# Layer-0 down-projection tail, the first four RPA value slabs, and the last layer norm: order of splits, roots and merges across ACT, Pool and DVE

A Trainium2 kernel in raw Bass, reviewed for correctness before it was run.

## The reference

~~~python
import math
import jax, jax.numpy as jnp
from jax import lax
import numpy as np
D_MODEL = 1024
BATCH = 1
SEQ = 512
DEPTH = 2
CHUNK = 64
N_MIXERS = 3
DEEPNORM_ALPHA = (2 * DEPTH) ** 0.25
DEEPNORM_BETA = (8 * DEPTH) ** -0.25
LN_EPS = 1e-5
RMS_EPS = 1e-6
NEG_INF = -1e30
GLA_HEADS = 4
GLA_DK = D_MODEL // 2 // GLA_HEADS
GLA_DV = D_MODEL // GLA_HEADS
GLA_GATE_RANK = 16
GLA_TAU = 16.0
GLA_HK = GLA_HEADS * GLA_DK
GLA_HV = GLA_HEADS * GLA_DV
RPA_HEADS = 16
RPA_HEAD_DIM = D_MODEL // RPA_HEADS
RPA_LEFT_CHUNKS = 8
RPA_BAND = (RPA_LEFT_CHUNKS + 1) * CHUNK
RPA_MAX_REL = 128
MLA_HEADS = 8
MLA_NOPE = 128
MLA_ROPE = 64
MLA_V = 128
MLA_Q_RANK = 384
MLA_KV_RANK = 256
MLA_QK = MLA_NOPE + MLA_ROPE
ROPE_BASE = 10000.0
Q_BLOCK = 128
FFN_HIDDEN = -(-8 * D_MODEL // (3 * 256)) * 256
N_GLA = len(range(0, DEPTH, N_MIXERS))
N_RPA = len(range(1, DEPTH, N_MIXERS))
N_MLA = len(range(2, DEPTH, N_MIXERS))
kernel_name = "hybrid_gla_chunkrel_mla_deepnorm"
def layer_norm(x, g, b):
    xf = x.astype(jnp.float32)
    mu = jnp.mean(xf, -1, keepdims=True)
    var = jnp.mean(jnp.square(xf - mu), -1, keepdims=True)
    y = (xf - mu) * lax.rsqrt(var + LN_EPS)
    return (y * g.astype(jnp.float32) + b.astype(jnp.float32)).astype(x.dtype)
def rms_norm(x, g):
    xf = x.astype(jnp.float32)
    y = xf * lax.rsqrt(jnp.mean(jnp.square(xf), -1, keepdims=True) + RMS_EPS)
    return (y * g.astype(jnp.float32)).astype(x.dtype)
def gla_mixer(x, w_in, w_gate_up, b_gate, norm_g, w_out):
    B, S, _ = x.shape
    nc = S // CHUNK
    f32 = jnp.float32
    q, k, v, r, g_low = jnp.split(
        x @ w_in, [GLA_HK, 2 * GLA_HK, 2 * GLA_HK + GLA_HV, 2 * GLA_HK + 2 * GLA_HV], axis=-1)
    log_a = jax.nn.log_sigmoid((g_low @ w_gate_up + b_gate).astype(f32)) / GLA_TAU
    def to_chunks(t, d):
        return t.astype(f32).reshape(B, nc, CHUNK, GLA_HEADS, d).transpose(0, 3, 1, 2, 4)
    q = to_chunks(q, GLA_DK) * (GLA_DK ** -0.5)
    k = to_chunks(k, GLA_DK)
    v = to_chunks(v, GLA_DV)
    cum = jnp.cumsum(to_chunks(log_a, GLA_DK), axis=3)
    total = cum[:, :, :, -1:, :]
    q_dec = q * jnp.exp(cum)
    k_inv = k * jnp.exp(-cum)
    k_end = k * jnp.exp(total - cum)
    causal = jnp.tril(jnp.ones((CHUNK, CHUNK), dtype=bool))
    a = jnp.where(causal, jnp.einsum('bhcid,bhcjd->bhcij', q_dec, k_inv), 0.0)
    o_intra = jnp.einsum('bhcij,bhcjv->bhciv', a, v)
    decay = jnp.swapaxes(jnp.exp(total), -1, -2)
    def step(state, inp):
        qd, ke, vc, dc = inp
        o = jnp.einsum('bhid,bhdv->bhiv', qd, state)
        state = state * dc + jnp.einsum('bhjd,bhjv->bhdv', ke, vc)
        return state, o
    state0 = jnp.zeros((B, GLA_HEADS, GLA_DK, GLA_DV), f32)
    xs = (jnp.moveaxis(q_dec, 2, 0), jnp.moveaxis(k_end, 2, 0),
          jnp.moveaxis(v, 2, 0), jnp.moveaxis(decay, 2, 0))
    _, o_inter = lax.scan(step, state0, xs)
    o = o_intra + jnp.moveaxis(o_inter, 0, 2)
    o = o.transpose(0, 2, 3, 1, 4).reshape(B, S, GLA_HEADS, GLA_DV)
    mu = jnp.mean(o, -1, keepdims=True)
    var = jnp.mean(jnp.square(o - mu), -1, keepdims=True)
    o = ((o - mu) * lax.rsqrt(var + LN_EPS)).reshape(B, S, GLA_HV) * norm_g.astype(f32)
    y = jax.nn.silu(r.astype(f32)) * o
    return y.astype(x.dtype) @ w_out
def rpa_mixer(x, w_in, rel_bias, w_out):
    B, S, _ = x.shape
    nc = S // CHUNK
    pad = RPA_LEFT_CHUNKS * CHUNK
    q, k, v = jnp.split(x @ w_in, 3, axis=-1)
    q = q.reshape(B, nc, CHUNK, RPA_HEADS, RPA_HEAD_DIM) * (RPA_HEAD_DIM ** -0.5)
    padw = ((0, 0), (pad, 0), (0, 0), (0, 0))
    k = jnp.pad(k.reshape(B, S, RPA_HEADS, RPA_HEAD_DIM), padw)
    v = jnp.pad(v.reshape(B, S, RPA_HEADS, RPA_HEAD_DIM), padw)
    band_pos = jnp.arange(RPA_BAND)
    rel = jnp.clip(pad + jnp.arange(CHUNK)[:, None] - band_pos[None, :],
                   -RPA_MAX_REL, RPA_MAX_REL) + RPA_MAX_REL
    bias = rel_bias[:, rel].astype(jnp.float32)
    def one_chunk(c):
        q_c = lax.dynamic_index_in_dim(q, c, axis=1, keepdims=False)
        k_c = lax.dynamic_slice_in_dim(k, c * CHUNK, RPA_BAND, axis=1)
        v_c = lax.dynamic_slice_in_dim(v, c * CHUNK, RPA_BAND, axis=1)
        s = jnp.einsum('bihd,bjhd->bhij', q_c, k_c).astype(jnp.float32) + bias
        valid = (c * CHUNK - pad + band_pos) >= 0
        p = jax.nn.softmax(jnp.where(valid, s, NEG_INF), axis=-1)
        return jnp.einsum('bhij,bjhd->bihd', p.astype(v_c.dtype), v_c)
    o = lax.map(one_chunk, jnp.arange(nc))
    o = o.transpose(1, 0, 2, 3, 4).reshape(B, S, RPA_HEADS * RPA_HEAD_DIM)
    return o @ w_out
def rope_tables(S):
    inv = ROPE_BASE ** (-jnp.arange(0, MLA_ROPE, 2, dtype=jnp.float32) / MLA_ROPE)
    ang = jnp.arange(S, dtype=jnp.float32)[:, None] * inv[None, :]
    return jnp.cos(ang), jnp.sin(ang)
def apply_rope(t, cos, sin):
    extra = t.ndim - 3
    c = cos.reshape(cos.shape[0], *([1] * extra), cos.shape[1])
    s = sin.reshape(sin.shape[0], *([1] * extra), sin.shape[1])
    t1, t2 = jnp.split(t.astype(jnp.float32), 2, axis=-1)
    return jnp.concatenate([t1 * c - t2 * s, t1 * s + t2 * c], -1).astype(t.dtype)
def mla_mixer(x, w_in, q_norm_g, kv_norm_g, w_uq, w_ukv, w_out):
    B, S, _ = x.shape
    c_q, c_kv, k_rope = jnp.split(x @ w_in, [MLA_Q_RANK, MLA_Q_RANK + MLA_KV_RANK], axis=-1)
    q = (rms_norm(c_q, q_norm_g) @ w_uq).reshape(B, S, MLA_HEADS, MLA_QK)
    kv = (rms_norm(c_kv, kv_norm_g) @ w_ukv).reshape(B, S, MLA_HEADS, MLA_NOPE + MLA_V)
    q_nope, q_rope = jnp.split(q, [MLA_NOPE], axis=-1)
    k_nope, v = jnp.split(kv, [MLA_NOPE], axis=-1)
    cos, sin = rope_tables(S)
    q_rope = apply_rope(q_rope, cos, sin)
    k_rope = apply_rope(k_rope, cos, sin)
    scale = MLA_QK ** -0.5
    nqb = S // Q_BLOCK
    qn_b = jnp.moveaxis((q_nope * scale).reshape(B, nqb, Q_BLOCK, MLA_HEADS, MLA_NOPE), 1, 0)
    qr_b = jnp.moveaxis((q_rope * scale).reshape(B, nqb, Q_BLOCK, MLA_HEADS, MLA_ROPE), 1, 0)
    k_chunk = jnp.arange(S) // CHUNK
    def one_block(args):
        qn, qr, i = args
        s = (jnp.einsum('bqhd,bkhd->bhqk', qn, k_nope)
             + jnp.einsum('bqhr,bkr->bhqk', qr, k_rope)).astype(jnp.float32)
        q_chunk = (i * Q_BLOCK + jnp.arange(Q_BLOCK)) // CHUNK
        mask = k_chunk[None, :] <= q_chunk[:, None]
        p = jax.nn.softmax(jnp.where(mask, s, NEG_INF), axis=-1)
        return jnp.einsum('bhqk,bkhd->bqhd', p.astype(v.dtype), v)
    o = lax.map(one_block, (qn_b, qr_b, jnp.arange(nqb)))
    o = jnp.moveaxis(o, 0, 1).reshape(B, S, MLA_HEADS * MLA_V)
    return o @ w_out
def swiglu(x, w_in, w_out):
    gate, up = jnp.split(x @ w_in, 2, axis=-1)
    return (jax.nn.silu(gate) * up) @ w_out
def _w(k, shape, fan_in, scale=1.0):
    return jax.random.normal(k, shape, jnp.float32) * (scale * fan_in ** -0.5)
def setup_inputs(seed: int = 0) -> dict:
    key = jax.random.key(seed)
    ks = jax.random.split(key, 20)
    D = D_MODEL
    gla_cols = 2 * GLA_HK + 2 * GLA_HV + GLA_GATE_RANK
    mla_cols = MLA_Q_RANK + MLA_KV_RANK + MLA_ROPE
    return {
        "x": jax.random.normal(ks[0], (BATCH, SEQ, D), jnp.float32),
        "gla_w_in": _w(ks[1], (N_GLA, D, gla_cols), D),
        "gla_w_gate_up": _w(ks[2], (N_GLA, GLA_GATE_RANK, GLA_HK), GLA_GATE_RANK),
        "gla_b_gate": 0.1 * jax.random.normal(ks[3], (N_GLA, GLA_HK), jnp.float32),
        "gla_norm_g": 1.0 + 0.02 * jax.random.normal(ks[4], (N_GLA, GLA_HV), jnp.float32),
        "gla_w_out": _w(ks[5], (N_GLA, GLA_HV, D), GLA_HV, DEEPNORM_BETA),
        "rpa_w_in": _w(ks[6], (N_RPA, D, 3 * D), D),
        "rpa_rel_bias": 0.5 * jax.random.normal(ks[7], (N_RPA, RPA_HEADS, 2 * RPA_MAX_REL + 1), jnp.float32),
        "rpa_w_out": _w(ks[8], (N_RPA, D, D), D, DEEPNORM_BETA),
        "mla_w_in": _w(ks[9], (N_MLA, D, mla_cols), D),
        "mla_q_norm_g": 1.0 + 0.02 * jax.random.normal(ks[10], (N_MLA, MLA_Q_RANK), jnp.float32),
        "mla_kv_norm_g": 1.0 + 0.02 * jax.random.normal(ks[11], (N_MLA, MLA_KV_RANK), jnp.float32),
        "mla_w_uq": _w(ks[12], (N_MLA, MLA_Q_RANK, MLA_HEADS * MLA_QK), MLA_Q_RANK),
        "mla_w_ukv": _w(ks[13], (N_MLA, MLA_KV_RANK, MLA_HEADS * (MLA_NOPE + MLA_V)), MLA_KV_RANK),
        "mla_w_out": _w(ks[14], (N_MLA, MLA_HEADS * MLA_V, D), MLA_HEADS * MLA_V, DEEPNORM_BETA),
        "ffn_w_in": _w(ks[15], (DEPTH, D, 2 * FFN_HIDDEN), D),
        "ffn_w_out": _w(ks[16], (DEPTH, FFN_HIDDEN, D), FFN_HIDDEN, DEEPNORM_BETA),
        "ln_g": 1.0 + 0.02 * jax.random.normal(ks[17], (DEPTH, 2, D), jnp.float32),
        "ln_b": 0.02 * jax.random.normal(ks[18], (DEPTH, 2, D), jnp.float32),
    }
def reference(x, gla_w_in, gla_w_gate_up, gla_b_gate, gla_norm_g, gla_w_out,
              rpa_w_in, rpa_rel_bias, rpa_w_out,
              mla_w_in, mla_q_norm_g, mla_kv_norm_g, mla_w_uq, mla_w_ukv, mla_w_out,
              ffn_w_in, ffn_w_out, ln_g, ln_b):
    h = x
    for i in range(DEPTH):
        m, j = i % N_MIXERS, i // N_MIXERS
        if m == 0:
            y = gla_mixer(h, gla_w_in[j], gla_w_gate_up[j], gla_b_gate[j], gla_norm_g[j], gla_w_out[j])
        elif m == 1:
            y = rpa_mixer(h, rpa_w_in[j], rpa_rel_bias[j], rpa_w_out[j])
        else:
            y = mla_mixer(h, mla_w_in[j], mla_q_norm_g[j], mla_kv_norm_g[j],
                          mla_w_uq[j], mla_w_ukv[j], mla_w_out[j])
        h = layer_norm(DEEPNORM_ALPHA * h + y, ln_g[i, 0], ln_b[i, 0])
        h = layer_norm(DEEPNORM_ALPHA * h + swiglu(h, ffn_w_in[i], ffn_w_out[i]), ln_g[i, 1], ln_b[i, 1])
    return h
_drawn_inputs = setup_inputs
def setup_inputs(seed=0):
    import zlib
    import numpy as np
    out = dict(_drawn_inputs(seed))
    spreads = {}
    factors = {'gla_b_gate': 6.384, 'gla_norm_g': 8.0, 'rpa_rel_bias': 2.886}
    for name, (base, spread) in spreads.items():
        noise = np.random.default_rng([zlib.crc32(name.encode()), seed]).standard_normal(out[name].shape)
        drawn = base * np.exp(spread * noise) if base else spread * noise
        out[name] = __import__('jax').numpy.asarray(drawn.astype(out[name].dtype))
    for name, factor in factors.items():
        out[name] = (out[name] * factor).astype(out[name].dtype)
    return out
~~~

## The kernel before

This version passed the check below.

Parts that the change does not touch are left out, as marked.

~~~python
from contextlib import ExitStack
import numpy as np
import concourse.bass as bass
from concourse import mybir
F32 = mybir.dt.float32
F32R = mybir.dt.float32r
I32 = mybir.dt.int32
ALU = mybir.AluOpType
ACT = mybir.ActivationFunctionType
AX = mybir.AxisListType
P = 128
D_MODEL = 1024
SEQ = 512
DEPTH = 2
CHUNK = 64
ALPHA = (2 * DEPTH) ** 0.25
LN_EPS = 1e-5
ROOT_EPS = (LN_EPS / 1024) ** 0.5
ROOT_D = 1024 ** -0.5
NEG_INF = -1e30
KD = D_MODEL // P
TILES = SEQ // P
HALF = 512
CHUNKS = SEQ // CHUNK
GLA_HEADS = 4
GLA_DK = D_MODEL // 2 // GLA_HEADS
GLA_DV = D_MODEL // GLA_HEADS
GLA_RANK = 16
LOW = 32
GLA_TAU = 16.0
GLA_HK = GLA_HEADS * GLA_DK
GLA_HV = GLA_HEADS * GLA_DV
RPA_HEADS = 16
RPA_D = D_MODEL // RPA_HEADS
RPA_PAIRS = RPA_HEADS // 2
RPA_MAX_REL = 128
BIAS_ROW = 3 * P
FFN = -(-8 * D_MODEL // (3 * 256)) * 256
KF = FFN // P
SLAB = 1024
RING = 4
RAWS = 2
MORE_RAWS = 2
GLA_V = 0
GLA_R = GLA_V + KD
GLA_QK = GLA_R + KD
GLA_OUT = GLA_QK + 2 * GLA_HEADS
FFN_IN = [GLA_OUT + KD, 0]
JF = KF // 2
PRODUCTS = 7
BLOCKS = PRODUCTS * JF
DOWN = -(-BLOCKS // 4) * 2
SUM_BYTES = JF * HALF
LAST_SLAB = BLOCKS // 2
FFN_OUT = [FFN_IN[0] + 2 * KF, 0]
RPA_V = FFN_OUT[0] + DOWN
RPA_KQ = RPA_V + KD
RPA_OUT = RPA_KQ + 2 * RPA_PAIRS
FFN_IN[1] = RPA_OUT + KD
FFN_OUT[1] = FFN_IN[1] + 2 * KF
SLABS = FFN_OUT[1] + DOWN
TAIL = 4
WARM = 5
PLAIN = 4
FAST = KF - PLAIN
EARLY = [FFN_IN[0], RPA_V, FFN_IN[1]]
def early_of(n):
    for b in EARLY:
        if b <= n < b + TAIL:
            return n - b
    return None
def place_of(n):
    for b in EARLY:
        if b <= n < b + TAIL:
            return n - TAIL
        if b - TAIL <= n < b:
            return n + TAIL
    return n
def down_layer(n):
    for f in range(DEPTH):
        if FFN_OUT[f] <= n < FFN_OUT[f] + DOWN:
            return f
    return None
def down_runs(first):
    runs = []
# ... lines 86 to 107 left out
def build_program(nc, a):
    ctx = ExitStack()
    with ctx:
        place = [(nc.sbuf_base + 31) // 32 * 32]
        def sb_at(name, shape, dt, offset):
            return nc.alloc_sbuf_tensor_at("s_" + name, shape, dt, offset=offset)
        def sb(name, shape, dt=F32):
# ... lines 115 to 120 left out
        def sem(name):
            return ctx.enter_context(nc.semaphore(name))
# ... lines 123 to 160 left out
        UNITS = RPA_HEADS * TILES
        PAIR_UNITS = 2 * TILES
# ... lines 163 to 177 left out
        KB = 1024
# ... lines 179 to 192 left out
        SLOTS, FULL, HELD = raw_tables()
# ... lines 194 to 199 left out
        FIRST_PARTS = ((0, 4, 76, 80), (4, 6, 44, 46), (6, JF, 48, 71))
# ... lines 201 to 221 left out
        EARLY_TOKS, LATE_TOKS = slice(0, SEQ // 2), slice(SEQ // 2, SEQ)
# ... lines 223 to 240 left out
        get, _ = carve(on_at, region_end)
        g_e = get("g_e", [P, GLA_HEADS, SEQ])
        g_c = get("g_c", [P, GLA_HEADS, SEQ])
        get, _ = carve(kt_at, region_end)
        w_up = get("w_up", [GLA_RANK, GLA_HK])
        g_part = get("g_part", [P, SEQ])
        low_rows = get("low_rows", [P, SEQ], F32R)
        up_rows = get("up_rows", [P, GLA_HK], F32R)
        norm_g = sb_at("norm_g", [P, D_MODEL], F32, gate_at)
        keep = sb_at("keep", [P, SEQ], F32, prod_at)
        squared = sb_at("squared", [P, D_MODEL], F32, gate_at)
        centred = sb_at("centred", [P, D_MODEL], F32, prod_at)
        get, _ = carve(region, prod_end)
        r_v = get("r_v", [P, TILES, RPA_HEADS, 2, RPA_D], F32R)
        r_qk = [{name: get(f"{name}{parity}", [P, SEQ], F32R) for name in ("q_hi", "q_lo", "k_hi", "k_lo")} for parity in range(2)]
        pt_hi = get("pt_hi", [P, TILES * (TILES + 1), P], F32R)
        pt_lo = get("pt_lo", [P, TILES * (TILES + 1), P], F32R)
        r_o = [get(f"r_o{p}", [P, SEQ]) for p in range(RPA_PAIRS // 2)]
        r_b = get("r_b", [P, 2, 2, SEQ])
        r_o += [get(f"r_o{p}", [P, SEQ]) for p in range(RPA_PAIRS // 2, RPA_PAIRS)]
        r_half = get("r_half", [P, SEQ])
        inv_wide = get("inv_wide", [P, PAIR_UNITS, RPA_D])
        get, _ = carve(gb_at, region)
        r_p = get("r_p", [P, 4, SEQ])
        assert place[0] <= nc.sbuf_usable_end, (place[0], nc.sbuf_usable_end)
        bank = [ctx.enter_context(nc.psum_tensor(f"bank{i}", [P, HALF], F32)) for i in range(8)]
# ... lines 267 to 378 left out
        GLA_YT = 3
        LN_BANKS = [[(6, 7), (2, 3), (4, 5), (0, 1)], [(4, 5), (0, 1), (6, 7), (2, 3)],
                    [(0, 1), (2, 3), (4, 5), (6, 7)], [(4, 5), (6, 7), (0, 1), (2, 3)]]
        GLA_Y_BANKS = [(4, 5), (2, 3), (4, 5), (0, 1)]
        GLA_O_BANKS = [(2, 3), (0, 1), (2, 3), (0, 1)]
        GLA_U_BANKS = (6, 7)
        MIDDLE = P // 2 - 1
        EARLY_R = 3
        KE_TOKENS = SEQ - P
        FIRST = [(True, 0, slice(0, HALF)), (False, 0, slice(0, SEQ)),
                 (True, 1, slice(HALF, SLAB)), (False, 1, slice(0, SEQ))]
        X_BLOCKS = [(slice(2, 3), slice(3, 4)), (slice(4, 6),), (slice(6, 8),)]
        SUM_BANKS = [{"a": (0, 1), "e": 4, "f": 5, "g": 3}, {"a": (6, 7), "e": 4, "f": 5, "g": 3}]
        DOWN_BANKS = [{"x": (6, 7), "y": (4, 5), "z": (0, 1), "w": (2, 3)}, {"x": (0, 1), "y": (4, 5), "z": (6, 7), "w": (2, 3)}]
        INTO = ("x", "z", "y", "x", "y", "x", "w")
        TAIL_FROM = JF - (2 * TAIL - 1)
        SOURCES = (("down", 0), ("down", 2), ("sums", 0), ("sums", 1), ("down", 3), ("sums", 2), ("sums", 3))
        SUM_STEPS = ((0, "down", 0), (0, "down", 1), (1, "sums", 0), (1, "down", 3),
                     (2, "down", 1), (2, "down", 3), (3, "sums", 1), (3, "down", 2))
        SUM_READY = {2: 2, 3: 4, 5: 6, 6: 8}
        GATE_BANKS, UP_BANKS = [(6, 7), (0, 1)], [(2, 3), (2, 3)]
        V_HEADS = HALF // RPA_D
        RPA_V_BANKS = [4, 5, 0, 1, 2, 3, 6, 7]
# ... lines 402 to 404 left out
        def wait_product(engine, f, p):
            if p % 2 == 0:
                engine.wait_ge(product_done[f], p // 2 + 1)
            else:
                engine.wait_ge(slab_done, FFN_OUT[f] + JF * (p + 1) // 2)
        def parts_of(j):
            first, second = slice(0, SEQ // 2), slice(SEQ // 2, SEQ)
# ... lines 412 to 425 left out
        ROUNDS = [(p, tiles) for p in range(RPA_PAIRS) for tiles in ((0, 1), (2,), (3,))]
        PER_PAIR = 3
        INVERSIONS = PER_PAIR * (RPA_PAIRS - 1) + 1
        HEADS_FROM = PER_PAIR * (RPA_PAIRS - 1) - 1
# ... lines 430 to 446 left out
        def _(sp):
            def load_pair(pair, slot):
                sp.dma_start(raw[:, slot, :, :], a["stream"][pair]).then_inc(raw_full[slot], 16)
            for i, (of_slab, j, cols) in enumerate(FIRST):
                if of_slab:
                    sp.dma_start(raw[:, 0, 0, cols], a["stream"][0][:, 0, cols]).then_inc(first_full[i], 16)
            sp.dma_start(raw[:, 0, 1, :], a["stream"][0][:, 1, :]).then_inc(raw_full[0], 16)
            sp.wait_ge(first_full[3], 16)
            load_pair(1, 1)
            sp.dma_start(wg_raw[:, :, :], a["w_gate_down"]).then_inc(small_full, 16)
            sp.dma_start(w_up[:, :], a["w_gate_up"]).then_inc(small_full, 16)
            sp.dma_start(b_gate[:, :], a["b_gate"]).then_inc(small_full, 16)
            for pair in range(RAWS, SLABS // 2):
                slot, n = SLOTS[pair], place_of(2 * pair)
                f = down_layer(n)
                if HELD[pair] is not None:
                    sp.wait_ge(hi_done, 2 * HELD[pair] + 2)
                    sp.wait_ge(lo_done, 2 * HELD[pair] + 2)
                if f is None:
                    if slot >= RAWS:
                        sp.wait_ge(slab_done, FFN_OUT[0])
                    sp.dma_start(raw_pair(slot), a["stream"][pair]).then_inc(raw_full[slot], 16)
                    continue
                for p, j, blocks, at in down_runs(2 * (n - FFN_OUT[f])):
                    if slot >= RAWS:
                        sp.wait_ge(slab_done, FFN_OUT[f])
                    if p in SUM_READY:
                        sp.wait_ge(summed[f], 16 * SUM_READY[p])
                    array, which = SOURCES[p]
                    sp.dma_start(raw_pair(slot).rearrange("p a c -> p (a c)")[:, at * HALF:(at + blocks) * HALF],
                                 a[array][f, which, :, j * HALF:(j + blocks) * HALF]).then_inc(raw_full[slot], 16)
            for t in range(TILES - 1):
                sp.wait_ge(normed[3], t + 1)
                sp.dma_start(a["out"][t * P:(t + 1) * P, :], h[:, t, :]).then_inc(out_full, 16)
            for half in range(2):
                sp.wait_ge(normed[3], TILES + half)
                cols = slice(half * HALF, (half + 1) * HALF)
                sp.dma_start(a["out"][(TILES - 1) * P:, cols], h[:, TILES - 1, cols]).then_inc(out_full, 16)
            sp.wait_ge(out_full, 16 * (TILES + 1))
        @block.scalar
        def _(act):
# ... lines 488 to 518 left out
            def load_gb(n):
                if n > 0:
                    act.wait_ge(normed[n - 1], TILES)
                act.dma_start(ln_gb[:, :, :], a["ln_gb"][n].partition_broadcast(P)).then_inc(gb_full, 16)
            def token_major(which, n0, bank_of, copy_out):
# ... lines 524 to 533 left out
            def square(ln, t):
                act.wait_ge(mean_done, TILES * ln + t + 1)
                act.wait_ge(squares, TILES * ln + t)
                nc.scalar.activation(squared[:, :], h[:, t, :], ACT.Square, bias=neg_mean[:, t:t + 1], scale=ROOT_D,
                                     accum_out=variance[:, t:t + 1]).then_inc(squares, 1)
            def out_projection(n0, ln):
                banks = LN_BANKS[ln]
# ... lines 541 to 550 left out
            def operand_high(f, p, part=0):
                j0, j1, hi = op_his[op_set(p)][part]
                if p == 0:
                    act.wait_ge(half_prod[f], 2 * (2 * j1 - 2 - PLAIN) + 1)
                    act.wait_ge(slab_done, FFN_OUT[f] - 2)
                    if part == 2:
                        act.wait_ge(multiplied[f], 6 * FAST - 1)
# ... lines 558 to 562 left out
                else:
# ... lines 564 to 566 left out
                    src, sign = r_sum[:, :, :] if p < PRODUCTS - 1 else act_a[:, 1::2, LATE_TOKS], 1.0
                nc.scalar.activation(hi[:, :, :], src, ACT.Copy, scale=sign).then_inc(op_hi[f], 1)
            def down_projection(f, ln):
                n0, banks = FFN_OUT[f], LN_BANKS[ln]
                operand_before = {4: 1, 9: 2, 14: 3, 20: 4, 25: 5, 31: 6}
                for s in range(4, DOWN - TAIL):
                    if s in operand_before:
                        operand_high(f, operand_before[s])
                    if s == 33:
                        square(ln, 0)
                    if s == 35:
                        square(ln, 1)
                    split_hi(n0 + s)
                if ln == 1:
                    for j in range(TAIL):
                        split_hi(n0 + DOWN + j)
                for s in range(DOWN - TAIL, LAST_SLAB + 1):
                    split_hi(n0 + s)
                if ln == 3:
                    square(ln, 2)
                    square(ln, 3)
                    return
                turned_high(ln, 0, banks)
                turned_high(ln, 1, banks)
                square(ln, 2)
                square(ln, 3)
                turned_high(ln, 2, banks)
                turned_high(ln, 3, banks)
            def feed_forward(f, n0):
                banks = SUM_BANKS[f]
                def gate(c):
                    act.wait_ge(slab_done, n0 + 2 * c + 1)
                    if c >= 2:
                        act.wait_ge(prod_done[f], c - 1)
                    nc.scalar.activation(gate_s[:, c % 2, :], bank[GATE_BANKS[f][c % 2]][:, :], ACT.Silu).then_inc(silu_done[f], 1)
                def x_sums_high():
# ... lines 603 to 876 left out
            def spread_inverse():
                act.wait_ge(inverted, INVERSIONS)
                units = inv_sum[:, UNITS - PAIR_UNITS:]
                nc.scalar.activation(inv_wide[:, :, :], units.unsqueeze(2).to_broadcast([P, PAIR_UNITS, RPA_D]), ACT.Copy
                                     ).then_inc(inv_spread, 1)
            act.wait_ge(normed[1], TILES)
            act.wait_ge(k_hi_done, 1)
            nc.scalar.activation(row_sum[:, UNITS - 1:UNITS], r_qk[0]["k_hi"][:, 0:1].bitcast(F32), ACT.Exp, scale=0.0)
# ... lines 885 to 968 left out
        def _(pool):
            steps = [0]
            def own(ins):
                steps[0] += 1
                ins.then_inc(pool_step, 1)
                pool.wait_ge(pool_step, steps[0])
            def split_lo(n):
                place = place_of(n)
                cols, new = split_of(n)
                hi, lo = w_parts(n, cols)
                pool.wait_ge(hi_done, place + 1)
                nc.gpsimd.tensor_tensor(lo, raw_pair(SLOTS[place // 2])[:, n % 2, cols], hi.bitcast(F32), ALU.subtract).then_inc(lo_done, new)
            def roots(ln):
                for t in range(TILES):
                    pool.wait_ge(squares, TILES * ln + t + 1)
                    if ln == 3 and t == TILES - 1:
                        nc.gpsimd.tensor_tensor(rstd[:, t:t + 1], variance[:, t:t + 1], minus_half[:, 0:1], ALU.pow).then_inc(rstd_done, 1)
                        continue
                    own(nc.gpsimd.tensor_scalar(var_eps[:, t:t + 1], variance[:, t:t + 1], LN_EPS, None, ALU.add))
                    nc.gpsimd.tensor_tensor(rstd[:, t:t + 1], var_eps[:, t:t + 1], minus_half[:, 0:1], ALU.pow).then_inc(rstd_done, 1)
            def out_projection(n0, ln):
                for k in range(2):
                    split_lo(n0 + k + RING)
                pool.wait_ge(lo_done, place_of(n0 + KD - 1) + 1)
                roots(ln)
            def block_sum(f, step):
                to, array, which = SUM_STEPS[step]
                if step:
                    pool.wait_ge(summed[f], 16 * step)
                if step % 2:
                    nc.gpsimd.dma_start(a["sums"][f, to], a[array][f, which], accum_op=ALU.add, max_dma_last_dim=SUM_BYTES).then_inc(summed[f], 16)
                else:
                    nc.gpsimd.dma_start(a["sums"][f, to], a[array][f, which], max_dma_last_dim=SUM_BYTES).then_inc(summed[f], 16)
            def feed_forward(f, n0):
                def form_a22_low(i, j):
                    _, up_at, slot = blocks_of(n0, j)
                    pool.wait_ge(hi_done, i * 4 + (2 * j + n0 + 2 * PLAIN + 2))
                    pool.wait_ge(form_lo[f], i * 8 + (4 * j + 1))
                    nc.gpsimd.tensor_tensor(w_lo[:, up_at, HALF:], raw[:, slot, 1, HALF:], w_hi[:, up_at, HALF:].bitcast(F32),
                                            ALU.subtract).then_inc(lo_done, 2)
# ... lines 1009 to 1015 left out
                for n in range(FFN_OUT[f], FFN_OUT[f] + 2):
                    split_lo(n)
            nc.gpsimd.memset(ident[:, :], 0.0).then_inc(consts, 1)
            nc.gpsimd.memset(causal[:, :, :], 1.0).then_inc(consts, 1)
            nc.gpsimd.memset(minus_half[:, :], -0.5).then_inc(consts, 1)
            nc.gpsimd.memset(keep[:, :], 1.0).then_inc(consts, 1)
            pool.wait_ge(consts, 4)
            nc.gpsimd.affine_select(out=ident[:, :], in_=ident[:, :], compare_op=ALU.not_equal, fill=1.0, base=0,
                                    pattern=[[-1, P]], channel_multiplier=1).then_inc(consts, 1)
            nc.gpsimd.affine_select(out=causal[:, :, :], in_=causal[:, :, :], compare_op=ALU.is_ge, fill=0.0, base=0,
                                    pattern=[[0, GLA_HEADS], [1, P]], channel_multiplier=-1).then_inc(consts, 1)
            pool.wait_ge(consts, 6)
            nc.gpsimd.memset(keep[:, :].rearrange("p (t i) -> p t i", i=P)[:, :, 0:1], 0.0).then_inc(consts, 1)
            pool.wait_ge(lo_done, RING)
            for n in range(GLA_V, GLA_R):
                split_lo(n + RING)
            pool.wait_ge(norm_full, 16)
            for k in range(KD // 2):
                split_lo(GLA_R + k + RING)
            for half in range(2):
                for t in range(TILES):
                    if half == 0 and t == 2:
                        split_lo(GLA_R + KD // 2 + RING)
                    cols = slice(half * HALF, (half + 1) * HALF)
                    pool.wait_ge(tok_out[1], half * TILES + t + 1)
                    nc.gpsimd.tensor_tensor(g_rg[:, t, cols], g_rg[:, t, cols], norm_g[:, cols], ALU.mult).then_inc(rg_done, 1)
                if half == 0:
                    for k in range(1, KD // 2):
                        split_lo(GLA_R + KD // 2 + k + RING)
            for n in range(GLA_QK, GLA_OUT):
                split_lo(n + RING)
            for t in range(TILES):
                pool.wait_ge(o_stats, t + 1)
                own(nc.gpsimd.tensor_scalar(var_eps_o[:, t, :], mv_o[:, t, :, 1], LN_EPS, None, ALU.add))
                nc.gpsimd.tensor_tensor(rstd_o[:, t, :], var_eps_o[:, t, :], minus_half[:, :], ALU.pow).then_inc(o_rstd, 1)
            for n in range(FFN_IN[0], FFN_IN[0] + TAIL):
                split_lo(n)
            out_projection(GLA_OUT, 0)
            feed_forward(0, FFN_IN[0])
            roots(1)
            for n in range(RPA_V, RPA_KQ):
                split_lo(n + RING)
            def bias_relative(p):
                pool.wait_ge(bias_full[p % 2], 32 * (p // 2 + 1))
                for hd in range(2):
                    own(nc.gpsimd.tensor_scalar(r_b[:, p % 2, hd, 2 * P:], r_b[:, p % 2, hd, 2 * P:],
                                                far_bias[:, 2 * p + hd:2 * p + hd + 1], -1.0, ALU.subtract, ALU.mult))
                nc.gpsimd.memset(r_b[0:CHUNK, p % 2, :, 3 * P + CHUNK:], -NEG_INF).then_inc(bias_ready, 1)
            pool.wait_ge(slab_done, RPA_V)
            nc.gpsimd.memset(r_b[:, :, :, 0:2 * P], 0.0).then_inc(bias_zeroed, 1)
            pool.wait_ge(far_full, 16)
            bias_relative(0)
            split_lo(RPA_KQ + RING)
# ... lines 1069 to 1074 left out
            for p in range(RPA_PAIRS - 1):
                pool.wait_ge(o_hi, p + 1)
                nc.gpsimd.tensor_tensor(t_lo[:, p, :], r_o[p][:, :], t_hi[:, p, :].bitcast(F32), ALU.subtract).then_inc(o_lo, 1)
                if p in (1, 2):
                    split_lo(RPA_OUT + RING - 3 + p)
                if p == RPA_PAIRS - 3:
                    pool.wait_ge(lo_done, place_of(FFN_IN[1] + 1) + 1)
                    for n in range(2, TAIL):
                        split_lo(FFN_IN[1] + n)
# ... lines 1084 to 1087 left out
        def _(dve):
            steps = [0]
            def own(ins):
                steps[0] += 1
                ins.then_inc(dve_step, 1)
                dve.wait_ge(dve_step, steps[0])
            def split_low(n):
                place = place_of(n)
                cols, new = split_of(n)
# ... lines 1097 to 1099 left out
                nc.vector.tensor_tensor(lo, raw_pair(SLOTS[place // 2])[:, n % 2, cols], hi.bitcast(F32), ALU.subtract).then_inc(lo_done, new)
            def turned_low(which, t, banks):
                for half in range(2):
                    dve.wait_ge(turned_hi[which], 2 * t + half + 1)
                    nc.vector.tensor_tensor(
                        t_lo[:, 4 * half:4 * half + 4, t * P:(t + 1) * P],
                        bank[banks[t][half]][:, :].rearrange("p (k c) -> p k c", k=4),
                        t_hi[:, 4 * half:4 * half + 4, t * P:(t + 1) * P].bitcast(F32),
                        ALU.subtract).then_inc(turned_lo[which], 1)
            def means(ln, t):
                nc.vector.tensor_scalar(neg_mean[:, t:t + 1], half_sum[:, t, 0:1], half_sum[:, t, 1:2], -ROOT_D / D_MODEL,
                                        ALU.add, ALU.mult).then_inc(mean_done, 1)
                own(nc.vector.tensor_scalar(mean[:, t:t + 1], half_sum[:, t, 0:1], half_sum[:, t, 1:2], 1.0 / D_MODEL,
                                            ALU.add, ALU.mult))
            def centre(ln, t):
                if t == 0:
                    dve.wait_ge(gb_full, 16 * (ln + 1))
                else:
                    dve.wait_ge(normed[ln], t)
                own(nc.vector.scalar_tensor_tensor(out=centred[:, :], in0=h[:, t, :], scalar=mean[:, t:t + 1],
                                                   in1=ln_gb[:, 0, :], op0=ALU.subtract, op1=ALU.mult))
            def scale(ln, t, parts=1):
                dve.wait_ge(rstd_done, TILES * ln + t + 1)
                for part in range(parts):
                    cols = slice(part * D_MODEL // parts, (part + 1) * D_MODEL // parts)
                    nc.vector.scalar_tensor_tensor(out=h[:, t, cols], in0=centred[:, cols], scalar=rstd[:, t:t + 1],
                                                   in1=ln_gb[:, 1, cols], op0=ALU.mult, op1=ALU.add).then_inc(normed[ln], 1)
            def layer_norm(ln, n_end):
                banks = LN_BANKS[ln]
                def add_halves(t):
                    for half in range(2):
                        if t == TILES - 1 and half == 1:
                            dve.wait_ge(slab_done, n_end)
                        else:
                            dve.wait_ge(acc_done, TILES * ln + t + 1)
                        cols = slice(half * HALF, (half + 1) * HALF)
                        own(nc.vector.scalar_tensor_tensor(out=h[:, t, cols], in0=h[:, t, cols], scalar=ALPHA,
                                                           in1=bank[banks[t][half]][:, :], op0=ALU.mult, op1=ALU.add,
# ... lines 1138 to 1156 left out
            def operand_low(f, p, part):
                j0, j1, lo = op_los[op_set(p)][part]
                js = slice(j0, j1)
                if p == 0:
                    dve.wait_ge(op_hi[f], part + 1)
                    if part == 2:
                        dve.wait_ge(slab_done, FFN_OUT[f])
                    hi = op_his[0][part][2][:, :, :]
                    nc.vector.scalar_tensor_tensor(out=lo[:, :, :], in0=act_a[:, 2 * j0:2 * j1:2, EARLY_TOKS], scalar=-1.0,
                                                   in1=hi.bitcast(F32), op0=ALU.mult, op1=ALU.subtract).then_inc(op_lo[f], 1)
                    return
                dve.wait_ge(op_hi[f], hi_parts_until(p, 0))
                hi = op_his[op_set(p)][0][2][:, js, :]
                if p == 1:
                    dve.wait_ge(slab_done, FFN_OUT[f])
                    src = act_a[:, 2 * j0 + 1:2 * j1:2, EARLY_TOKS]
                elif p < PRODUCTS - 1:
# ... lines 1174 to 1176 left out
                nc.vector.tensor_tensor(lo[:, :, :], src, hi.bitcast(F32), ALU.subtract).then_inc(op_lo[f], 1)
            def operand_sum(f, p):
                a11, a12, a21, a22 = (act_a[:, first::2, toks] for toks in (EARLY_TOKS, LATE_TOKS) for first in range(2))
                if p == 2:
                    dve.wait_ge(slab_done, FFN_OUT[f])
                    dve.wait_ge(half_prod[f], 2 * FAST)
                else:
# ... lines 1184 to 1186 left out
                nc.vector.tensor_tensor(r_sum[:, :, :], first, second, ALU.subtract).then_inc(r_summed[f], 1)
            def merge(f, p, t, half, first=False, minus=False, last=False):
                cols = slice(half * HALF, (half + 1) * HALF)
                total = half_sum[:, t, half:half + 1] if last else None
                nc.vector.scalar_tensor_tensor(out=h[:, t, cols], in0=h[:, t, cols], scalar=ALPHA if first else 1.0,
                                               in1=bank[DOWN_BANKS[f][INTO[p]][t % 2]][:, :], op0=ALU.mult,
                                               op1=ALU.subtract if minus else ALU.add, accum_out=total).then_inc(merged[f], 1)
            def down_projection(f, ln):
                n0, banks = FFN_OUT[f], LN_BANKS[ln]
                early, late = (0, 1), (2, 3)
                def low(s):
                    split_low(n0 + s)
                low(2)
                operand_low(f, 0, 2)
                low(3)
                low(4)
                operand_low(f, 1, 0)
                low(5)
                operand_low(f, 1, 1)
                low(6)
                operand_sum(f, 2)
                low(7)
                low(8)
                wait_product(dve, f, 0)
                for t in early:
                    merge(f, 0, t, 0, first=True, minus=True)
                low(9)
                operand_low(f, 2, 0)
                low(10)
                operand_low(f, 2, 1)
                low(11)
                operand_sum(f, 3)
                low(12)
                low(13)
                wait_product(dve, f, 1)
                dve.wait_ge(merged[f], 2)
                for t in early:
                    merge(f, 1, t, 0, last=True)
# ... lines 1225 to 1253 left out
                wait_product(dve, f, 4)
                dve.wait_ge(merged[f], 8)
                for t in early:
                    merge(f, 4, t, 1, last=True)
                low(31)
                operand_low(f, 6, 0)
                low(32)
                operand_low(f, 6, 1)
                dve.wait_ge(merged[f], 10)
                means(ln, 0)
                means(ln, 1)
                low(33)
                centre(ln, 0)
                low(34)
                scale(ln, 0)
                low(35)
                centre(ln, 1)
                if ln == 1:
                    for j in range(TAIL):
                        split_low(n0 + DOWN + j)
                for s in range(DOWN - TAIL, LAST_SLAB + 1):
                    low(s)
                scale(ln, 1)
                wait_product(dve, f, 5)
                for t in late:
                    merge(f, 5, t, 0, first=True, minus=True)
                for t in late:
                    merge(f, 5, t, 1, last=True)
                if ln == 1:
                    turned_low(ln, 0, banks)
                    turned_low(ln, 1, banks)
                dve.wait_ge(merged[f], 14)
                if ln == 3:
                    t = TILES - 1
                    own(nc.vector.tensor_scalar(first_term[:, :], half_sum[:, t, 1:2], -ROOT_D / D_MODEL, ROOT_EPS,
                                                ALU.mult, ALU.add))
                dve.wait_ge(acc_done, TILES * (ln + 1))
                merge(f, 6, 2, 0, last=True)
                dve.wait_ge(merged[f], 15)
                means(ln, 2)
                centre(ln, 2)
                scale(ln, 2)
                dve.wait_ge(slab_done, n0 + DOWN)
                t = TILES - 1
                merge(f, 6, t, 0, last=True)
                dve.wait_ge(merged[f], 16)
                if ln == 1:
                    means(ln, t)
                    centre(ln, t)
                    scale(ln, t)
                    turned_low(ln, 2, banks)
                    turned_low(ln, 3, banks)
                    return
                nc.vector.tensor_scalar(neg_mean[:, t:t + 1], half_sum[:, t, 0:1], -ROOT_D / D_MODEL, first_term[:, 0:1],
                                        ALU.mult, ALU.add).then_inc(mean_done, 1)
                own(nc.vector.tensor_scalar(mean[:, t:t + 1], half_sum[:, t, 0:1], half_sum[:, t, 1:2], 1.0 / D_MODEL,
                                            ALU.add, ALU.mult))
                centre(ln, t)
                scale(ln, t, 2)
            def sum_x(f, ln):
                t1, t2, t3 = (x_sums[name]["sum"] for name in ("t1", "t2", "t3"))
                for t in (2, 3):
                    now, then = slice((t - 2) * P, (t - 1) * P), slice((t - 2) * P, (t - 1) * P)
                    b12, b22 = (bank[LN_BANKS[ln][t][half]][:, :].rearrange("p (k c) -> p k c", k=4) for half in range(2))
                    own(nc.vector.tensor_tensor(t1[:, :, now], b12, t_hi[:, 0:KD // 2, then].bitcast(F32), ALU.subtract))
                    own(nc.vector.tensor_tensor(t1[:, :, now], t1[:, :, now], t_lo[:, 0:KD // 2, then].bitcast(F32), ALU.subtract))
                nc.vector.tensor_copy(mean[:, 0:1], mean[:, 0:1]).then_inc(x_summed[f], 1)
                for t in (2, 3):
                    now = slice((t - 2) * P, (t - 1) * P)
# ... lines 1323 to 1333 left out
                nc.vector.tensor_tensor(t4_sum[:, :, :], t4_sum[:, :, :], t_lo[:, KD // 2:, EARLY_TOKS].bitcast(F32),
                                        ALU.add).then_inc(x_summed[f], 1)
                dve.wait_ge(x_summed[f], 4)
            def feed_forward(f, n0):
                banks = SUM_BANKS[f]
                def plain_prod(c):
                    dve.wait_ge(slab_done, n0 + 2 * c + 2)
                    dve.wait_ge(silu_done[f], c + 1)
                    nc.vector.tensor_tensor(act_a[:, c, :], gate_s[:, c % 2, :], bank[UP_BANKS[f][c % 2]][:, :],
                                            ALU.mult).then_inc(prod_done[f], 1)
                def sums_31(i, j):
                    _, up_at, slot = blocks_of(n0, j)
# ... lines 1346 to 1349 left out
                    nc.vector.tensor_tensor(s1_sum[:, up_at, 0:HALF], raw[:, slot, 1, 0:HALF], raw[:, slot, 1, HALF:],
                                            ALU.add).then_inc(w_summed[f], 1)
                def sums_24(i, j):
                    _, up_at, slot = blocks_of(n0, j)
# ... lines 1354 to 1378 left out
                def gate_of_early(i, j):
                    out = parts_of(j)[0]
                    dve.wait_ge(copied[f], i * 6 + (3 * j + 1))
                    dve.wait_ge(multiplied[f], i * 12 + (6 * j + 4))
                    nc.vector.tensor_tensor(out, out, bank[banks["e"]][:, EARLY_TOKS], ALU.add).then_inc(combined[f], 1)
                def u3(i, j):
                    out = parts_of(j)[1]
                    dve.wait_ge(copied[f], i * 6 + (3 * j + 2))
                    nc.vector.tensor_tensor(out, out, bank[banks["f"]][:, EARLY_TOKS], ALU.add).then_inc(combined[f], 1)
                def up_of_late(i, j):
                    out = parts_of(j)[2]
                    dve.wait_ge(copied[f], i * 6 + (3 * j + 3))
                    nc.vector.tensor_tensor(out, out, bank[banks["f"]][:, EARLY_TOKS], ALU.add).then_inc(combined[f], 1)
                def up_of_early(i, j):
                    out = parts_of(j)[1]
                    dve.wait_ge(multiplied[f], i * 12 + (6 * j + 6))
                    dve.wait_ge(combined[f], i * 8 + (4 * j + 2))
                    nc.vector.tensor_tensor(out, out, bank[banks["g"]][:, EARLY_TOKS], ALU.add).then_inc(combined[f], 1)
                def hidden(i, j, toks, gate_part, up_part, gates):
                    dve.wait_ge(gated[f], i * 4 + (2 * j + gates))
                    dve.wait_ge(combined[f], i * 8 + (4 * j + 4))
                    nc.vector.tensor_tensor(act_a[:, bass.ds(i * 2 + (PLAIN + j), 1), toks], gate_part, up_part,
                                            ALU.mult).then_inc(half_prod[f], 1)
                def hidden_early(i, j):
                    hidden(i, j, EARLY_TOKS, gate_s[:, bass.ds(j, 1), EARLY_TOKS], gate_s[:, bass.ds(j, 1), LATE_TOKS], 1)
# ... lines 1404 to 1738 left out
        def _(pe):
# ... lines 1740 to 2155 left out
            PIECES = {0: (0, 6), 2: (0, 3), 3: (0, 7)}
            FIRST_PIECES = {0: (0, 5), 2: (1, 4), 3: (0, 6)}
            LEAD = 7
            LAST_PARTS = {HEADS_FROM: ((0, 1), ()), HEADS_FROM + 1: ((2,), (3, 4)), HEADS_FROM + 3: ((), (5, 6, 7))}
# ... lines 2160 to 2232 left out
def kernel(x, gla_w_in, gla_w_gate_up, gla_b_gate, gla_norm_g, gla_w_out,
# ... lines 2234 to 2273 left out
    aps = {n: nc.dram_tensor(n, v.shape, mybir.dt.from_np(v.dtype), kind="ExternalInput").ap() for n, v in arrays.items()}
    aps["bias_rows"] = nc.dram_tensor("bias_rows", (RPA_HEADS, P, BIAS_ROW), F32, kind="Internal").ap()
    aps["sums"] = nc.dram_tensor("sums", (DEPTH, 4, P, JF * HALF), F32, kind="Internal").ap()
    aps["out"] = nc.dram_tensor("out", (SEQ, D_MODEL), F32, kind="ExternalOutput").ap()
# ... lines 2278 to 2281 left out
~~~

## The change

The first four RPA value slabs are no longer streamed ahead of the down projection's last four slabs. They now follow in natural order, with their high halves interleaved with the transposed tiles on ACT and their low halves shared between DVE (one slab) and Pool (three slabs). In the last layer norm, tile 2 is centred into its own buffer, so scaling tile 1 can wait until after the merges and the tail has less serial work on DVE. Some merges and operand sums are also reordered to take work off DVE's critical path.

~~~diff
--- before.py
+++ after.py
@@ -69,9 +69,9 @@
         if b <= n < b + TAIL:
             return n - b
     return None
 def place_of(n):
-    for b in EARLY:
+    for b in (FFN_IN[0], FFN_IN[1]):
         if b <= n < b + TAIL:
             return n - TAIL
         if b - TAIL <= n < b:
             return n + TAIL
@@ -249,8 +249,9 @@
         norm_g = sb_at("norm_g", [P, D_MODEL], F32, gate_at)
         keep = sb_at("keep", [P, SEQ], F32, prod_at)
         squared = sb_at("squared", [P, D_MODEL], F32, gate_at)
         centred = sb_at("centred", [P, D_MODEL], F32, prod_at)
+        last_centred = sb_at("last_centred", [P, D_MODEL], F32, region)
         get, _ = carve(region, prod_end)
         r_v = get("r_v", [P, TILES, RPA_HEADS, 2, RPA_D], F32R)
         r_qk = [{name: get(f"{name}{parity}", [P, SEQ], F32R) for name in ("q_hi", "q_lo", "k_hi", "k_lo")} for parity in range(2)]
         pt_hi = get("pt_hi", [P, TILES * (TILES + 1), P], F32R)
@@ -462,10 +463,8 @@
                 if HELD[pair] is not None:
                     sp.wait_ge(hi_done, 2 * HELD[pair] + 2)
                     sp.wait_ge(lo_done, 2 * HELD[pair] + 2)
                 if f is None:
-                    if slot >= RAWS:
-                        sp.wait_ge(slab_done, FFN_OUT[0])
                     sp.dma_start(raw_pair(slot), a["stream"][pair]).then_inc(raw_full[slot], 16)
                     continue
                 for p, j, blocks, at in down_runs(2 * (n - FFN_OUT[f])):
                     if slot >= RAWS:
@@ -576,18 +575,19 @@
                         square(ln, 0)
                     if s == 35:
                         square(ln, 1)
                     split_hi(n0 + s)
-                if ln == 1:
-                    for j in range(TAIL):
-                        split_hi(n0 + DOWN + j)
                 for s in range(DOWN - TAIL, LAST_SLAB + 1):
                     split_hi(n0 + s)
                 if ln == 3:
                     square(ln, 2)
                     square(ln, 3)
                     return
+                split_hi(RPA_V)
+                split_hi(RPA_V + 1)
                 turned_high(ln, 0, banks)
+                split_hi(RPA_V + 2)
+                split_hi(RPA_V + 3)
                 turned_high(ln, 1, banks)
                 square(ln, 2)
                 square(ln, 3)
                 turned_high(ln, 2, banks)
@@ -977,16 +977,18 @@
                 cols, new = split_of(n)
                 hi, lo = w_parts(n, cols)
                 pool.wait_ge(hi_done, place + 1)
                 nc.gpsimd.tensor_tensor(lo, raw_pair(SLOTS[place // 2])[:, n % 2, cols], hi.bitcast(F32), ALU.subtract).then_inc(lo_done, new)
+            def root(ln, t):
+                pool.wait_ge(squares, TILES * ln + t + 1)
+                if ln == 3 and t == TILES - 1:
+                    nc.gpsimd.tensor_tensor(rstd[:, t:t + 1], variance[:, t:t + 1], minus_half[:, 0:1], ALU.pow).then_inc(rstd_done, 1)
+                    return
+                own(nc.gpsimd.tensor_scalar(var_eps[:, t:t + 1], variance[:, t:t + 1], LN_EPS, None, ALU.add))
+                nc.gpsimd.tensor_tensor(rstd[:, t:t + 1], var_eps[:, t:t + 1], minus_half[:, 0:1], ALU.pow).then_inc(rstd_done, 1)
             def roots(ln):
                 for t in range(TILES):
-                    pool.wait_ge(squares, TILES * ln + t + 1)
-                    if ln == 3 and t == TILES - 1:
-                        nc.gpsimd.tensor_tensor(rstd[:, t:t + 1], variance[:, t:t + 1], minus_half[:, 0:1], ALU.pow).then_inc(rstd_done, 1)
-                        continue
-                    own(nc.gpsimd.tensor_scalar(var_eps[:, t:t + 1], variance[:, t:t + 1], LN_EPS, None, ALU.add))
-                    nc.gpsimd.tensor_tensor(rstd[:, t:t + 1], var_eps[:, t:t + 1], minus_half[:, 0:1], ALU.pow).then_inc(rstd_done, 1)
+                    root(ln, t)
             def out_projection(n0, ln):
                 for k in range(2):
                     split_lo(n0 + k + RING)
                 pool.wait_ge(lo_done, place_of(n0 + KD - 1) + 1)
@@ -1051,9 +1053,14 @@
             for n in range(FFN_IN[0], FFN_IN[0] + TAIL):
                 split_lo(n)
             out_projection(GLA_OUT, 0)
             feed_forward(0, FFN_IN[0])
-            roots(1)
+            root(1, 0)
+            root(1, 1)
+            for n in range(RPA_V + 1, RPA_V + TAIL):
+                split_lo(n)
+            root(1, 2)
+            root(1, 3)
             for n in range(RPA_V, RPA_KQ):
                 split_lo(n + RING)
             def bias_relative(p):
                 pool.wait_ge(bias_full[p % 2], 32 * (p // 2 + 1))
@@ -1110,20 +1117,22 @@
                 nc.vector.tensor_scalar(neg_mean[:, t:t + 1], half_sum[:, t, 0:1], half_sum[:, t, 1:2], -ROOT_D / D_MODEL,
                                         ALU.add, ALU.mult).then_inc(mean_done, 1)
                 own(nc.vector.tensor_scalar(mean[:, t:t + 1], half_sum[:, t, 0:1], half_sum[:, t, 1:2], 1.0 / D_MODEL,
                                             ALU.add, ALU.mult))
-            def centre(ln, t):
+            def centred_of(ln, t):
+                return last_centred if (ln, t) == (3, 2) else centred
+            def centre(ln, t, behind=0):
                 if t == 0:
                     dve.wait_ge(gb_full, 16 * (ln + 1))
                 else:
-                    dve.wait_ge(normed[ln], t)
-                own(nc.vector.scalar_tensor_tensor(out=centred[:, :], in0=h[:, t, :], scalar=mean[:, t:t + 1],
+                    dve.wait_ge(normed[ln], t - behind)
+                own(nc.vector.scalar_tensor_tensor(out=centred_of(ln, t)[:, :], in0=h[:, t, :], scalar=mean[:, t:t + 1],
                                                    in1=ln_gb[:, 0, :], op0=ALU.subtract, op1=ALU.mult))
             def scale(ln, t, parts=1):
                 dve.wait_ge(rstd_done, TILES * ln + t + 1)
                 for part in range(parts):
                     cols = slice(part * D_MODEL // parts, (part + 1) * D_MODEL // parts)
-                    nc.vector.scalar_tensor_tensor(out=h[:, t, cols], in0=centred[:, cols], scalar=rstd[:, t:t + 1],
+                    nc.vector.scalar_tensor_tensor(out=h[:, t, cols], in0=centred_of(ln, t)[:, cols], scalar=rstd[:, t:t + 1],
                                                    in1=ln_gb[:, 1, cols], op0=ALU.mult, op1=ALU.add).then_inc(normed[ln], 1)
             def layer_norm(ln, n_end):
                 banks = LN_BANKS[ln]
                 def add_halves(t):
@@ -1203,11 +1212,11 @@
                 operand_low(f, 1, 0)
                 low(5)
                 operand_low(f, 1, 1)
                 low(6)
-                operand_sum(f, 2)
                 low(7)
                 low(8)
+                operand_sum(f, 2)
                 wait_product(dve, f, 0)
                 for t in early:
                     merge(f, 0, t, 0, first=True, minus=True)
                 low(9)
@@ -1267,44 +1276,46 @@
                 low(34)
                 scale(ln, 0)
                 low(35)
                 centre(ln, 1)
-                if ln == 1:
-                    for j in range(TAIL):
-                        split_low(n0 + DOWN + j)
                 for s in range(DOWN - TAIL, LAST_SLAB + 1):
                     low(s)
-                scale(ln, 1)
                 wait_product(dve, f, 5)
+                if ln == 1:
+                    scale(ln, 1)
+                    split_low(RPA_V)
                 for t in late:
                     merge(f, 5, t, 0, first=True, minus=True)
-                for t in late:
                     merge(f, 5, t, 1, last=True)
                 if ln == 1:
                     turned_low(ln, 0, banks)
-                    turned_low(ln, 1, banks)
                 dve.wait_ge(merged[f], 14)
-                if ln == 3:
-                    t = TILES - 1
-                    own(nc.vector.tensor_scalar(first_term[:, :], half_sum[:, t, 1:2], -ROOT_D / D_MODEL, ROOT_EPS,
-                                                ALU.mult, ALU.add))
                 dve.wait_ge(acc_done, TILES * (ln + 1))
                 merge(f, 6, 2, 0, last=True)
                 dve.wait_ge(merged[f], 15)
                 means(ln, 2)
-                centre(ln, 2)
-                scale(ln, 2)
-                dve.wait_ge(slab_done, n0 + DOWN)
                 t = TILES - 1
-                merge(f, 6, t, 0, last=True)
-                dve.wait_ge(merged[f], 16)
                 if ln == 1:
+                    turned_low(ln, 1, banks)
+                    centre(ln, 2)
+                    scale(ln, 2)
+                    dve.wait_ge(slab_done, n0 + DOWN)
+                    merge(f, 6, t, 0, last=True)
+                    dve.wait_ge(merged[f], 16)
                     means(ln, t)
                     centre(ln, t)
                     scale(ln, t)
                     turned_low(ln, 2, banks)
                     turned_low(ln, 3, banks)
                     return
+                own(nc.vector.tensor_scalar(first_term[:, :], half_sum[:, t, 1:2], -ROOT_D / D_MODEL, ROOT_EPS,
+                                            ALU.mult, ALU.add))
+                centre(ln, 2, 1)
+                scale(ln, 1)
+                scale(ln, 2)
+                dve.wait_ge(slab_done, n0 + DOWN)
+                merge(f, 6, t, 0, last=True)
+                dve.wait_ge(merged[f], 16)
                 nc.vector.tensor_scalar(neg_mean[:, t:t + 1], half_sum[:, t, 0:1], -ROOT_D / D_MODEL, first_term[:, 0:1],
                                         ALU.mult, ALU.add).then_inc(mean_done, 1)
                 own(nc.vector.tensor_scalar(mean[:, t:t + 1], half_sum[:, t, 0:1], half_sum[:, t, 1:2], 1.0 / D_MODEL,
                                             ALU.add, ALU.mult))
~~~

## The check

The check is the build for the chip, then a run in the instruction-level simulator with its race detector on. The run must end, and the outputs must be finite and agree with the reference within bounds. The ways it can end:

A. it passes
B. a data race: two accesses to the same memory (SBUF, PSUM or DRAM) that nothing orders, a PSUM bank conflict among them
C. a semaphore race: a wait that different increments can meet, or an increment or clear that is not ordered with a wait and can change what the wait sees
D. deadlock or hang: instructions wait on each other for ever, whether the build finds the cycle, the simulator stops, or the run times out
E. NaN or inf turns up in an output or on the way
F. wrong values: finite, but they differ from the reference by more than the check allows
G. a read of memory that was never written or still holds another tile's data, or an access out of bounds
H. the build refuses the kernel: no space, an operand or instruction that the hardware rules do not allow, or a check of the builder such as low-precision accumulation
I. the chip stops the program with an error

## The review, before the run

Constants: `FFN_OUT[0]` = 76, `DOWN` = 40, `RPA_V` = 116, `LAST_SLAB` = 38. With the swap gone, down slabs 36..39 take places 112..115 and RPA_V..RPA_V+3 take 116..119.

**hi_done.** In the visible code ACT increments it in place order: slabs 36..38, then RPA_V, +1, `turned_high(ln, 0, banks)`, +2, +3. This agrees with the new `place_of`. Slab 38 presumably counts two through `split_of`, as before. Safe.

**lo_done, the place that deserves the least trust.** Two engines increment this semaphore, and every reader treats its value as "all places below this are split". Before the change DVE made every increment from `low(2)` of this down projection up to 120. Pool's next increment came after `roots(1)`, whose tile 3 needs `means(1, 3)`, and DVE issues that after all its low splits. That chain ordered the handover.

After the change DVE does `split_low(RPA_V)`, and Pool does `for n in range(RPA_V + 1, RPA_V + TAIL): split_lo(n)` directly after `root(1, 1)`.
- `root(1, 1)` needs only squares for tile 1. Those come from `means(ln, 1)`, which DVE issues before `low(33)`.
- `split_lo` itself waits only for `hi_done >= place + 1`, which is 118 for RPA_V+1. ACT reaches that without any visible wait on DVE's low half of RPA_V.

Pool's increments are therefore unordered with DVE's for RPA_V, and possibly with those for slabs 37 and 38. The Trainium skill's architecture overview says that engines run in parallel and meet only through semaphores, so likely timing orders nothing.

With 116 reached, DVE adds 1 and Pool adds 1+1+1.
- If, as the two-slot rotation suggests, the pair after next reuses pair 58's raw slot, SP waits for `lo_done` >= 2*58+2 = 118. DVE's RPA_V plus Pool's RPA_V+1 can meet that, and so can Pool's RPA_V+1 and RPA_V+2. The second set would let the DMA overwrite raw data that DVE has yet to read.
- A PE wait of 117 for RPA_V can be met by Pool's RPA_V+1 alone.
- Pool's second increment waits for `turned_high(ln, 0)`. That needs tile 0 normalised, and DVE does so at `scale(ln, 0)`, well before RPA_V. It closes nothing.

Elsewhere the kernel guards this handover: `pool.wait_ge(lo_done, place_of(FFN_IN[1] + 1) + 1)` stands before Pool takes slabs 2 and 3 of `FFN_IN[1]`. The new loop has no such wait. A hidden line in DVE's `split_low` could order DVE after earlier increments, but it cannot hold Pool back.

**Raw slots.** The dropped `slab_done` wait for non-down pairs looks redundant. The RPA pairs no longer sit among the down places, and any earlier holder of an extra slot was itself loaded after that wait. `raw_tables` is not shown.

**last_centred.** It covers 4 KB at `region`, where `act_a` (44 KB) appears to begin. The last reads of `act_a` are ACT's and DVE's for operand 6. DVE waits for `op_hi` before its own read, well before `centre(ln, 2, 1)`. Probably safe, though the layout is hidden.

**centred in ln 3.** Tile 1 stays in `centred` until `scale(ln, 1)`. Tile 2 uses the other buffer, and tile 3 waits for `normed[3]` >= 3. `behind=1` gives a wait of 1, already met. Safe.

**merged.** Product 5 still adds four before the wait for 14. Each merge touches its own half of `h` and the same bank as before. `first_term` follows the wait for 14. Safe.

**Progress.** `operand_sum(f, 2)` now follows `low(8)`. ACT needs it only before its split of slab 9, so no cycle forms. `split_low(RPA_V)` needs ACT's split, whose raw load needs only earlier splits. Pool's `root(1, 2)` follows three splits that do not depend on it.

**Numerics.** The arithmetic is unchanged; only its order across engines moves.

Chances: A 0.19, B 0.11, C 0.59, D 0.05, E 0.01, F 0.02, G 0.02, H 0.01, I 0.00.

Forecast: C

## The result

The version failed with a semaphore race.

~~~text
SemaphoreRace: Pool (I-2599) increments semaphore 111:lo_done from 116 to 117 and is not ordered after SP (I-399)'s wait for it >= 112, which can be met by DVE (I-3669) (incremented it to 112) and also by this update: on hardware the wait may pass after either.
~~~

## The repair

A later version passed the same check. Against the failing version:

~~~diff
--- before.py
+++ after.py
@@ -1050,18 +1050,19 @@
                 pool.wait_ge(o_stats, t + 1)
                 own(nc.gpsimd.tensor_scalar(var_eps_o[:, t, :], mv_o[:, t, :, 1], LN_EPS, None, ALU.add))
                 nc.gpsimd.tensor_tensor(rstd_o[:, t, :], var_eps_o[:, t, :], minus_half[:, :], ALU.pow).then_inc(o_rstd, 1)
             for n in range(FFN_IN[0], FFN_IN[0] + TAIL):
                 split_lo(n)
             out_projection(GLA_OUT, 0)
             feed_forward(0, FFN_IN[0])
             root(1, 0)
             root(1, 1)
+            pool.wait_ge(lo_done, RPA_V + 1)
             for n in range(RPA_V + 1, RPA_V + TAIL):
                 split_lo(n)
             root(1, 2)
             root(1, 3)
             for n in range(RPA_V, RPA_KQ):
                 split_lo(n + RING)
             def bias_relative(p):
                 pool.wait_ge(bias_full[p % 2], 32 * (p // 2 + 1))
                 for hd in range(2):
~~~

## Why

**Cause.** `lo_done` is one counter that two engines add to. Each reader shown takes a value of m to mean that the low halves of places 0 to m-1 are finished. That holds only if additions arrive in place order whenever the adding engine changes.

The change breaks that at one handover. DVE now does `split_low(RPA_V)`. Pool does `for n in range(RPA_V + 1, RPA_V + TAIL): split_lo(n)` straight after `root(1, 1)`. Before the change Pool's next addition stood behind all of `roots(1)`. Its last trip needs `means(1, 3)`, which DVE issues after every low split of this down projection, so the handover was ordered.

Now, past its earlier work, Pool needs two things from other engines:
- The squares of tile 1. Their `means(ln, 1)` stands before `low(33)`.
- `pool.wait_ge(hi_done, place + 1)`, which is 118 for RPA_V+1. ACT meets it, and no line shown puts it behind DVE's low half of RPA_V.

**The numbers.** `FFN_OUT[0]` is 76, so down slabs 34 and 35 have places 110 and 111. SP's wait is `2 * HELD[pair] + 2`. The value 112 gives HELD = 55, the pair holding those two slabs. DVE's addition to 112 is the one for slab 35.

The Pool addition in the message goes from 116 to 117. Places 0 to 115 account for a count of 116, if slab 38 counts two, and RPA_V is place 116. DVE issues RPA_V after all its down slabs. Had that addition been in, every place up to 116 would have counted and the value would already have been at least 117. So the counter reached 117 while the low half of RPA_V was still missing. The checker reported the hazard against SP's wait for 112: Pool's addition was not ordered after it and could also be what meets it.

**The repair.** Its single line is `pool.wait_ge(lo_done, RPA_V + 1)`, in front of Pool's loop. While Pool waits there it adds nothing, so 117 can come only from all other additions through place 116, ending with DVE's RPA_V. When Pool adds, the count is well past 112, and Pool cannot be what carries it there. This restores the meaning of the counter and does not merely quiet the checker.

The lines shown give no cycle, and the repaired version ran to its end. Pool issues `root(1, 1)` before the new wait. DVE needs that root for `scale(ln, 1)`, which stands before `split_low(RPA_V)`. `root(1, 2)` comes after Pool's loop, and DVE needs it only at `scale(ln, 2)`, after `split_low(RPA_V)`.

**Unrelated lines.** The repaired version passed with everything else unchanged. That covers the dropped `slab_done` wait on SP, the smaller `place_of` list, `last_centred`, the moved `operand_sum(f, 2)` and the reordered merges.

**Not settled.** `raw_tables` is left out, so the load that the wait for 112 guards is not shown. It probably comes after pair 58, because otherwise `raw_full` and `hi_done` would put Pool's addition behind SP's wait. PE's use of `lo_done` and the body of `split_hi` are left out too.

## On a chip

Probably yes: raw data could be overwritten before DVE read it. This rests on the code's counting and on the skill's architecture overview, which says engines synchronise only through semaphores. PE's lines and `raw_tables` are left out, and whether SP's wait for 112 would itself pass too early is not shown.

## The review in hindsight

The review named both the cause and the letter. The deciding step was following Pool's path to its first new addition and finding that it met DVE only through squares of tile 1 and `hi_done`: "Pool's increments are therefore unordered with DVE's for RPA_V". It also pointed at the existing guard `pool.wait_ge(lo_done, place_of(FFN_IN[1] + 1) + 1)`, and the repair has that same form.

One part was narrower than the report. It looked for the damaged wait at 117 and 118, the latter "as the two-slot rotation suggests", while the checker reported SP's earlier wait for 112. Nothing shown makes the hazards at 117 and 118 wrong. The visible lines `RAWS = 2`, `MORE_RAWS = 2` and `if slot >= RAWS:` show slots beyond two, so a wait on a lower pair could still be open when Pool adds. Working back from each SP wait value, 2 * HELD + 2, for pairs below 58 would have raised the question whether older waits were exposed as well, though `raw_tables` is not shown.

## What to carry to other kernels

When a change moves some increments of a shared progress counter to another engine, find what orders the new engine's first increment after the old engine's last. For a wait on a different counter, check whether what meets it itself comes after that last increment: the squares of tile 3 did before the change, and the squares of tile 1 and `hi_done` did not after it. Look also at earlier waits that may still be pending, not only at those for the slabs that moved. A wait on the counter itself, for the total the other engine must have reached, restored the order here.
